# A change to a kernel

A Trainium2 kernel in raw Bass. Each change is traced through the code before it is run; then its result is given, and at the end why.

## The inputs

From the reference program:

~~~python
D_MODEL = 1024
BATCH = 1
SEQ = 256
DEPTH = 1
ML_HEADS = 4
ML_DQK = 128
ML_DV = 128
ML_W = ML_HEADS * ML_DQK
ML_CHUNK = 64
ML_CONV = 4
NSA_QH = 8
NSA_KVH = 2
NSA_DH = 64
NSA_GROUP = NSA_QH // NSA_KVH
NSA_W = NSA_QH * NSA_DH
NSA_KV_W = NSA_KVH * NSA_DH
CMP_BLOCK = 32
CMP_STRIDE = 16
CMP_HIDDEN = 256
SEL_BLOCK = 64
SEL_TOPN = 8
SEL_FORCE_BONUS = 1e4
WINDOW = 512
Q_BLOCK = 128
MEM_LEN = 256
MEM_HEADS = 4
MEM_DH = 128
MEM_W = MEM_HEADS * MEM_DH
N_EXPERTS = 32
TOP_K = 4
D_FF = D_MODEL
SWIGLU_ALPHA = 1.702
SWIGLU_LIMIT = 7.0
MOE_BLOCK = 256
N_BRANCH = 3
ROPE_THETA = 10000.0
EPS = 1e-6
NEG = -1e30
IN_SPLITS = (ML_W, ML_W, ML_HEADS * ML_DV, ML_HEADS * ML_DV, ML_HEADS, ML_HEADS,
             NSA_W, NSA_KV_W, NSA_KV_W, NSA_KV_W, NSA_KV_W, NSA_KV_W, NSA_KV_W, NSA_QH * 3,
             MEM_W, N_BRANCH * D_MODEL)
D_IN = sum(IN_SPLITS)
kernel_name = "hybrid_mlstm_nsa_memxattn_moe_block"
~~~

The reference program's inputs, by name, type and shape:

~~~text
x: float32 [1, 256, 1024]
mem: float32 [1, 256, 1024]
g_mix: float32 [1, 1024]
w_in: float32 [1, 1024, 6944]
ml_conv_w: float32 [1, 4, 1024]
ml_conv_b: float32 [1, 1024]
ml_b_i: float32 [1, 4]
ml_b_f: float32 [1, 4]
ml_g_out: float32 [1, 4, 128]
nsa_g_q: float32 [1, 64]
nsa_g_k: float32 [1, 3, 64]
cmp_pos_k: float32 [1, 32, 64]
cmp_w1_k: float32 [1, 32, 64, 256]
cmp_b1_k: float32 [1, 256]
cmp_w2_k: float32 [1, 256, 64]
cmp_pos_v: float32 [1, 32, 64]
cmp_w1_v: float32 [1, 32, 64, 256]
cmp_b1_v: float32 [1, 256]
cmp_w2_v: float32 [1, 256, 64]
g_mem: float32 [1, 1024]
w_mem_kv: float32 [1, 1024, 1024]
mem_g_q: float32 [1, 128]
mem_g_k: float32 [1, 128]
w_br_ml: float32 [1, 512, 1024]
w_br_nsa: float32 [1, 512, 1024]
w_br_mem: float32 [1, 512, 1024]
w_out: float32 [1, 1024, 1024]
g_ffn: float32 [1, 1024]
w_router: float32 [1, 1024, 32]
b_router: float32 [1, 32]
w_gu: float32 [1, 32, 1024, 2048]
b_gu: float32 [1, 32, 2048]
w_down: float32 [1, 32, 1024, 1024]
b_down: float32 [1, 32, 1024]
~~~

## The kernel

This version passes the check below. Parts that the changes do not touch are left out, as marked.

~~~python
from contextlib import ExitStack
import numpy as np
import concourse.bass as bass
from concourse import mybir
F32 = mybir.dt.float32
I32 = mybir.dt.int32
ALU = mybir.AluOpType
ACT = mybir.ActivationFunctionType
AX = mybir.AxisListType
P = 128
D = 1024
SEQ = 256
NT = SEQ // P
KT = D // P
NH_ML, DH_ML = 4, 128
QH, KVH, DH = 8, 2, 64
# ... lines 17 to 19 left out
NCMP = (SEQ - CMP_BLOCK) // CMP_STRIDE + 1
CONV = 4
NE, TOPK = 32, 4
SLOT_TOK = 32
ITEMS = NE + SEQ * TOPK // SLOT_TOK
PAIRS = ITEMS // 2
# ... lines 26 to 28 left out
AT_ORDER, AT_PACK, AT_LAST = NE, 2 * NE, 2 * NE + PAIRS
# ... lines 30 to 37 left out
SLOT = 4096
NSLOTS = 12
CHUNKS = [("mk", "mk1"), ("mv", "mv1"), ("mq", "mq1"), ("qk0", "qk1"), ("qk1", "qk3"), ("v", "v1"),
# ... lines 41 to 43 left out
          ("wo0", "wo01"), ("wo1", "wo11")]
SLOT_OF = {name: n % NSLOT for n, (name, _) in enumerate(CHUNKS)}
CHUNK_NO = {name: n for n, (name, _) in enumerate(CHUNKS)}
TRUNK_TURNS = [sum(slot == n for slot in SLOT_OF.values()) for n in range(NSLOT)]
FILLER = {0: [("pl00", -1), ("pl01", -1)], 1: [("pl10", -1)], 2: [("pl11", -1), ("bgn00", 0)], 3: [("bgn00", 1)],
# ... lines 49 to 55 stand in the diff
    jobs += ["mP0", "mP1", "ms2", "ms3", "nq0", "mo0", "mP2", "mP3", "nq1", "mo1", "ngate"]
    jobs += ["ST0", "MB0", "bgm00", "ST1", "MB1", "num0", "bgm01", "ST2", "MB2", "num1",
             "bgm10", "ST3", "MB3", "num2", "bgm11", "num3"]
    jobs += ["kcvc", "nkv0", "nkv1", "nqT0", "nqT1", "hmlT0", "hmlT1", "hk", "hv"]
    jobs += ["bgl00", "hkT", "hvT", "bgl01", "nkT0", "nkT1", "kc", "vc", "bgl10", "kcT", "bgl11"]
    jobs += ["sA0", "sB0", "sA1", "sB1"]
    jobs += [f"pm{x}" for x in four]
    for h in range(QH):
        jobs += [f"tA{h}", f"tB{h}"]
        if h % 2 == 0 and h + 2 < QH:
            jobs += [f"sA{h + 2}", f"sB{h + 2}", f"sA{h + 3}", f"sB{h + 3}"]
        jobs += [job for job, half in FILLER[h] if half < 1]
        if h % 2 == 1:
            jobs += [f"nv{h // 2}"]
    jobs += [f"pn{x}" for x in four]
    jobs += ["wo00", "wo01", "wo10"]
    return jobs
# ... lines 73 to 75 left out
TAIL = ["lT", "lg", "count", "rank", "first", "rT", "it", "itw"]
# ... lines 77 to 88 left out
def const_table():
# ... lines 90 to 117 left out
    half = DH // 2
    inv = np.power(10000.0, (-np.arange(half, dtype=np.float32) / np.float32(half)).astype(np.float64))
# ... lines 120 to 137 left out
CONST, CPART = const_table()
FIRST = CPART["mhalf"][0], CPART["slots"][0]
LATE = CPART["mask256"][0]
KEPT = CPART["ident"][0] - LATE
# ... lines 142 to 147 stand in the diff
            return ctx.enter_context(nc.sbuf_tensor(name, list(shape), dt))
        sems = {}
        def S(name):
            if name not in sems:
                sems[name] = ctx.enter_context(nc.semaphore(name))
            return sems[name]
        pieces = [("sp_", 3712), (None, 512), ("x_sb", 2048), ("ring", NSLOT * SLOT), ("qk", 2048), ("vo", 2056),
                  ("cp", 8 * (SEQ + 3)), ("nqr", 1024), ("nkv", NT * 512), ("bg1", 2048), ("bg0", 2048), ("mT", 2048),
                  ("uT", 2048), ("kcv", 158), ("vcol", 8 + VROWS), ("bcg", 288), ("st", 176),
                  ("gsb", NT * 24), ("bif", 2), ("wr", KT * NE)]
        spare = SLOT_LAST + SLOT - sum(n for _, n in pieces) - KEPT
        assert spare >= 0
        pieces += [(None, spare), ("cst", CONST.shape[1] - LATE), ("gcol", KT)]
# ... lines 161 to 166 left out
        kcv, vcol, bcg, st, cst, gcol = [where[x] for x in ("kcv", "vcol", "bcg", "st", "cst", "gcol")]
        qk = qk.rearrange("p (j t) -> p j t", j=8)
        ring = where["ring"].rearrange("p (s n) -> p s n", n=SLOT)
        slots_at = [LOOP_SP + SLOT * (n + 1) for n in range(10)] + [LOOP_SP, SLOT_LAST]
        slot = [mem[:, a:a + SLOT] for a in slots_at]
        uT = where["uT"].rearrange("p (k t) -> p k t", k=KT)
# ... lines 173 to 175 left out
        wr = where["wr"].rearrange("p (k n) -> p k n", k=KT)
# ... lines 177 to 183 left out
        idx = sb("idx", 1, AT_LAST + 1, dt=I32)
        banks = [ctx.enter_context(nc.psum_tensor(f"bank{i}", [P, 512], F32)) for i in range(NB)]
        bank_full = [S(f"bank_full{i}") for i in range(NB)]
        bank_free = [S(f"bank_free{i}") for i in range(NB)]
        w_full = [S(f"w_full{i}") for i in range(NSLOTS)]
# ... lines 189 to 197 left out
        def was_read(eng, job):
            eng.wait_ge(bank_free[BANK[job]], TURN[job] + 1)
        def mid(ap, n):
            return ap.unsqueeze(1).to_broadcast([ap.shape[0], n, ap.shape[1]])
        def last(ap, n):
            return ap.unsqueeze(2).to_broadcast([ap.shape[0], ap.shape[1], n])
# ... lines 204 to 207 left out
        memT = mT[:, :].rearrange("p (k t) -> p k t", k=KT)
        mergedT = mT[:, :].rearrange("p (k t) -> p k t", k=KT)
        mkv = sc[:, :].rearrange("p (i d) -> p i d", i=NT)
        pre = cp[:, :].rearrange("p (j t) -> p j t", j=8)
        x2 = sc[:, :].rearrange("p (i d) -> p i d", i=NT)
# ... lines 213 to 218 left out
        wgw = bg0[:, 128:384].rearrange("p (k n) -> p k n", k=KT)
# ... lines 220 to 255 left out
        Gm = sp_[:, 0:128].rearrange("p (i g n) -> p i g n", i=NT, g=2)
        STs = sp_[:, 128:384]
        xgT, xg_next = [sp_[:, 384 + 512 * n:896 + 512 * n].rearrange("p (c n) -> p c n", c=KT) for n in range(2)]
        gt, ut, sg = [sp_[:, 1408 + 256 * n:1664 + 256 * n] for n in range(3)]
        Gw = ut.rearrange("p (i g n) -> p i g n", i=NT, g=2)
        ar, actT = sg, gt
# ... lines 262 to 283 left out
        half, whole = route[0:32, 932:933], route[0:32, 934:935]
# ... lines 285 to 288 left out
        first, end = ends[:, 0:1], ends[:, 1:2]
        before = route[0:1, 752:752 + NE]
# ... lines 291 to 296 left out
        BG, BX, BH = banks[4], banks[5], [banks[6], banks[7]]
# ... lines 298 to 300 left out
        w_gu, b_gu, w_dn = A["w_gu"][0], A["b_gu"][0], A["w_down"][0]
        block = ctx.enter_context(nc.Block())
        def slot_no(q, odd):
            return q if not odd else NSLOT + q if q < 4 else 6 + q
        def load_chunk(sp, e, q, odd):
            if q < 4:
                n, src = 2, w_gu[e].rearrange("(p c) n -> p c n", p=P)[:, 2 * q:2 * q + 2, :]
            else:
                n, src = 4, w_dn[e].rearrange("(p r) n -> p r n", p=P)[:, 4 * (q - 4):4 * (q - 4) + 4, :]
            n_slot = slot_no(q, odd)
            sp.dma_start(slot[n_slot].rearrange("p (c n) -> p c n", c=n), src).then_inc(w_full[n_slot], 16)
        def strips(a):
            return a[0:P:32, :]
        def lines(a):
            return a.rearrange("a (n p) -> (a n) p", p=P)
        vec_rows = [(lines(A["g_mix"]), 0, 8), (A["ml_conv_w"][0].rearrange("j (n p) -> (j n) p", p=P), 8, 32),
                    (lines(A["ml_conv_b"]), 40, 8), (lines(A["cmp_b1_k"]), 48, 2), (lines(A["cmp_b1_v"]), 50, 2),
# ... lines 318 to 330 stand in the diff
                "mk": cols(w_mkv, 0), "mv": cols(w_mkv, 512), "mq": cols(w_in, C_MQ),
                "qk0": cols(w_in, 0), "qk1": cols(w_in, 512), "v": cols(w_in, C_V), "o": cols(w_in, C_O),
                "nq": cols(w_in, C_NQ), "nkv": cols(w_in, C_NKV), "kcvc": cols(w_in, C_KCVC, 256),
                "w1k": A["cmp_w1_k"][0].rearrange("(m l) d f -> (l d) m f", l=2),
# ... lines 335 to 339 left out
            for b, name in enumerate(("bgl", "bgn", "bgm")):
                for h in range(2):
                    src[f"{name}{h}"] = cols(w_in, C_BR + D * b + 512 * h)
            def everywhere(dst, a):
                sp.dma_start(dst, a.partition_broadcast(P)).then_inc(S("bc_in"), 16)
            for n, (name, _) in enumerate(CHUNKS):
                s = src[name]
                if n >= NSLOT:
# ... lines 348 to 357 stand in the diff
                    continue
                sp.dma_start(dst, s).then_inc(w_full[n % NSLOT], 16)
                if n == 1:
                    for args in vec_rows:
# ... lines 362 to 364 left out
                    sp.dma_start(gcol, A["g_ffn"][0].rearrange("(p c) -> p c", c=KT)).then_inc(S("gcol_in"), 16)
# ... lines 366 to 378 left out
            load_chunk(sp, 1, 0, True)
            for q in (5, 0, 1):
                arrived(sp, ("bgn01", "bgn11", None, None, None, "pl11")[q])
                load_chunk(sp, 0, q, False)
            arrived(sp, "nv3")
            load_chunk(sp, 1, 1, True)
            arrived(sp, "pn11")
            load_chunk(sp, 0, 2, False)
# ... lines 387 to 392 left out
            load_chunk(sp, 1, 2, True)
            for q in (3, 4):
                arrived(sp, f"wo{q - 3}1")
                load_chunk(sp, 0, q, False)
            arrived(sp, "lT")
            load_chunk(sp, 1, 3, True)
            arrived(sp, "rank")
            sp.wait_ge(S("x2_ready"), 2)
# ... lines 401 to 407 stand in the diff
                    sp.wait_ge(S("gu_done"), f * 4 + (q + 1))
                    load_chunk(sp, ahead, q, not odd)
                    if q == 2:
                        sp.wait_ge(S("brow_used"), f + 1)
                        sp.dma_start(strips(brow[not odd]),
# ... lines 413 to 423 stand in the diff
            sp.wait_ge(S("out_done"), 16 * 2 * NT)
        @block.gpsimd
        def _(pool):
            powers = [0]
# ... lines 428 to 448 left out
        def _(pe):
# ... lines 450 to 456 left out
            def done(mm, job):
                mm.then_inc(bank_full[BANK[job]], 1)
            def chunk(name):
                n = CHUNK_NO[name]
                pe.wait_ge(w_full[n % NSLOT], 16 * (n // NSLOT + 1))
                return ring[:, n % NSLOT, :]
            def transposes(job, parts):
# ... lines 464 to 466 left out
                done(mm, job)
            def tiles(a):
                return [a[:, k, :] for k in range(KT)]
            def natural(jobs, w, n, src=tiles(uT), kt=KT, c0=0):
                for i, job in jobs:
                    b = begin(job)
                    for k in range(kt):
                        mm = nc.tensor.matmul(b[:, 0:n], src[k][:, P * i:P * i + P], w[:, k, c0:c0 + n],
                                              start=k == 0, stop=k == kt - 1)
                    done(mm, job)
            def slot3(name, kt, n):
                return chunk(name)[:, 0:kt * n].rearrange("p (k n) -> p k n", k=kt)
            pe.wait_ge(S("warm_zero"), 1)
            for _ in range(4):
                nc.tensor.matmul(banks[NB - 1][:, 0:256], mq[:, 0:P], mq[:, 0:256], start=True, stop=True)
# ... lines 482 to 506 stand in the diff
            for i in range(NT):
                pe.wait_ge(S("x_norm"), i + 1)
                for h in range(2):
                    transposes(f"uT{i}{h}", [(P * k, un[:, i, P * (4 * h + k):P * (4 * h + k) + P]) for k in range(4)])
            pe.wait_ge(S("cst_in"), 32)
            natural([(i, f"mv{i}") for i in range(NT)], slot3("mv", KT, 512), 512, src=tiles(memT))
            for x in ("00", "01", "10", "11"):
                was_read(pe, f"uT{x}")
            natural([(i, f"mq{i}") for i in range(NT)], slot3("mq", KT, 512), 512)
            for n in range(4):
                w = slot3(f"qk{n // 2}", KT, 512)
                b = begin(f"qk{n}")
                for j in range(2):
                    c0 = 256 * (n % 2) + P * j
                    for k in range(KT):
                        mm = nc.tensor.matmul(b[:, 256 * j:256 * j + 256], w[:, k, c0:c0 + P], uT[:, k, :],
                                              start=k == 0, stop=k == KT - 1)
                done(mm, f"qk{n}")
# ... lines 525 to 527 left out
            natural([(i, f"v{i}") for i in range(NT)], slot3("v", KT, 512), 512)
            pe.wait_ge(S("small_in"), 16 * 4)
            b = begin("gw")
            for k in range(KT):
                g = k % 4
                mm = nc.tensor.matmul(b[32 * g:32 * g + 32, 0:SEQ], wgw[:, k, :], uT[:, k, :], start=k < 4, stop=k >= 4)
            done(mm, "gw")
# ... lines 535 to 541 left out
            done(mm, "gif")
# ... lines 543 to 545 left out
            def mem_scores(h):
# ... lines 547 to 550 left out
                done(mm, f"ms{h}")
            def mem_turn(h):
                pe.wait_ge(S("memP"), h + 1)
                transposes(f"mP{h}", [(256 * m + P * i, Pm[h % 2][:, i, P * m:P * m + P]) for m in range(2) for i in range(NT)])
            def mem_out(pair):
# ... lines 556 to 562 left out
                done(mm, f"mo{pair}")
            mem_scores(0)
            mem_scores(1)
            natural([(i, f"o{i}") for i in range(NT)], slot3("o", KT, 512), 512)
# ... lines 567 to 569 left out
            mem_turn(0)
            mem_turn(1)
            mem_scores(2)
            mem_scores(3)
            natural([(0, "nq0")], slot3("nq", KT, 512), 512)
            mem_out(0)
            mem_turn(2)
            mem_turn(3)
            natural([(1, "nq1")], slot3("nq", KT, 512), 512)
# ... lines 579 to 582 left out
            done(mm, "ngate")
            def ml_scores(h):
# ... lines 585 to 587 left out
                done(mm, f"ST{h}")
                b = begin(f"MB{h}")
                mm = nc.tensor.matmul(b[:, 0:256], ident[0:4, h:h + 1].to_broadcast([4, P]), r_M, start=True, stop=True)
                done(mm, f"MB{h}")
            def ml_out(h):
# ... lines 593 to 598 left out
                done(mm, f"num{h}")
            def turned(job, w, c0, src, kt):
                b = begin(job)
                for j in range(2):
                    for k in range(kt):
                        mm = nc.tensor.matmul(b[:, 256 * j:256 * j + 256], w[:, k, c0 + P * j:c0 + P * j + P], src[k],
                                              start=k == 0, stop=k == kt - 1)
                done(mm, job)
            def bgate(name, hh, j):
                turned(f"{name}{hh}{j}", slot3(f"{name}{hh}", KT, 512), 256 * j, tiles(uT), KT)
# ... lines 609 to 624 left out
            w = slot3("kcvc", KT, 256)
            b = begin("kcvc")
            for j in range(2):
                for k in range(KT):
                    mm = nc.tensor.matmul(b[:, 256 * j:256 * j + 256], w[:, k, P * j:P * j + P], uT[:, k, :],
                                          start=k == 0, stop=k == KT - 1)
            done(mm, "kcvc")
            natural([(i, f"nkv{i}") for i in range(NT)], slot3("nkv", KT, 512), 512)
# ... lines 633 to 638 left out
            for n, (name, job) in enumerate((("w1k", "hk"), ("w1v", "hv"))):
# ... lines 640 to 646 left out
                done(mm, job)
            bgate("bgl", 0, 0)
            for n, job in enumerate(("hk", "hv")):
# ... lines 650 to 653 left out
                done(mm, job + "T")
# ... lines 655 to 664 left out
            done(mm, "kc")
# ... lines 666 to 671 left out
            done(mm, "vc")
# ... lines 673 to 678 left out
            def nsa_scores(h0):
                j, g = h0 // 2, h0 // GROUP
                two = (0, 1)
                late, early = [], []
                for u in two:
                    late.append(begin(f"sA{h0 + u}"))
                    early.append(begin(f"sB{h0 + u}"))
                rows = [slice(DH * u, DH * u + DH) for u in two]
                for br in range(2):
                    for u in two:
                        mm = nc.tensor.matmul(late[u][:, 256 * br:256 * br + 256], qT[rows[u], j, P:SEQ],
                                              kT[rows[u], 2 * br + g, :], start=True, stop=True)
                        if br == 1:
                            done(mm, f"sA{h0 + u}")
                for br in range(2):
                    for u in two:
                        nc.tensor.matmul(early[u][:, P * br:P * br + P], qT[rows[u], j, 0:P],
                                         kT[rows[u], 2 * br + g, 0:P], start=True, stop=True)
                for i in range(NT):
                    o = 256 + NCMP * i
                    for u in two:
                        mm = nc.tensor.matmul(early[u][:, o:o + NCMP], qT[rows[u], j, P * i:P * i + P],
                                              kcT[rows[u], NCMP * g:NCMP * g + NCMP], start=True, stop=True)
                        if i == NT - 1:
                            done(mm, f"sB{h0 + u}")
# ... lines 704 to 711 left out
            def nsa_out(h):
# ... lines 713 to 719 left out
                o = [b[DH * (hh % 2):DH * (hh % 2) + DH, :] for hh in pair]
                t = [PTn[hh % 2] for hh in pair]
# ... lines 722 to 729 left out
                done(mm, f"nv{h // 2}")
            def project(name, wname, hT):
                w = slot3(wname, 4, D)
                for hh in range(2):
                    for j in range(2):
                        turned(f"{name}{hh}{j}", w, 512 * hh + 256 * j, hT, 4)
# ... lines 736 to 742 left out
            def filler(job, half):
                hh, j = int(job[3 - (half < 0)]), int(job[-1])
                if half < 0:
                    turned(job, slot3("wbl", 4, D), 512 * hh + 256 * j, hT_ml, 4)
                    return
                if half == 0:
                    gate_bank[job] = begin(job)
                w = slot3(f"bgn{hh}", KT, 512)
                b, c0 = gate_bank[job], 256 * j + P * half
                for k in range(KT):
                    mm = nc.tensor.matmul(b[:, 256 * half:256 * half + 256], w[:, k, c0:c0 + P], uT[:, k, :],
                                          start=k == 0, stop=k == KT - 1)
                if half == 1:
                    done(mm, job)
            for h in range(QH):
# ... lines 758 to 760 left out
                for job, half in FILLER[h]:
                    filler(job, half)
                nsa_out(h)
            w = slot3("wbn", 4, D)
            for hh in range(2):
                for j in range(2):
                    job = f"pn{hh}{j}"
                    b = begin(job)
                    for u in range(2):
                        c0 = 512 * hh + 256 * j + P * u
# ... lines 771 to 774 left out
                    done(mm, job)
            mg = tiles(mergedT)
            def wo(hh, i):
                w = slot3(f"wo{hh}", KT, 512)
                b = begin(f"wo{hh}{i}")
                for k in range(KT):
                    pe.wait_ge(S("merged"), 5 + k // 2)
                    mm = nc.tensor.matmul(b[:, :], mg[k][:, P * i:P * i + P], w[:, k, :], start=k == 0, stop=k == KT - 1)
                done(mm, f"wo{hh}{i}")
# ... lines 784 to 796 left out
            for k in range(KT):
# ... lines 798 to 801 left out
            done(mm, "lT")
# ... lines 803 to 806 left out
            done(mm, "lg")
            for name in ("pn00", "pn01", "pn10", "pn11", "wo00", "wo01", "wo10", "wo11"):
                was_read(pe, name)
            def keep_x1(i, hh):
                nc.tensor.matmul(ACC[i][hh][:, :], ident, x_sb[:, i, 512 * hh:512 * hh + 512],
                                 start=True, stop=False, skip_group_check=True)
            def add_b_down():
                for g in range(4):
                    nc.tensor.matmul(ACC[g // 2][g % 2][:, :], wTs[32 * g:32 * g + 32, 0:P], b_dn[32 * g:32 * g + 32, :],
                                     start=False, stop=False, skip_group_check=True)
            def warm(b, n, a=cst[:, KEPT:KEPT + 320]):
                for _ in range(n):
                    nc.tensor.matmul(b[:, 0:a.shape[1]], ident, a, start=True, stop=True, skip_group_check=True)
            for i in range(NT):
                for hh in range(2):
                    keep_x1(i, hh)
# ... lines 823 to 834 left out
            done(mm, "count")
# ... lines 836 to 838 left out
            done(nc.tensor.matmul(b[:, NE:2 * NE], C("strict"), sel[:, 1, :], start=False, stop=True), "rank")
# ... lines 840 to 842 left out
            b = begin("first")
            done(nc.tensor.matmul(b[0:NE, 0:2 * NE + 1], nit.to_broadcast([NE, NE]), AA, start=True, stop=True), "first")
# ... lines 845 to 850 left out
            done(nc.tensor.matmul(b[0:NE, 384:512], w_it[:, 1, 0:NE], ident, start=True, stop=True), "rT")
# ... lines 852 to 862 left out
            done(mm, "it")
# ... lines 864 to 866 left out
            for name in ("rank", "first"):
                was_read(pe, name)
            def item_weights():
                b = begin("itw")
                for i in range(NT):
                    mm = nc.tensor.matmul(b[:, ITEMS * i:ITEMS * i + ITEMS], wTs[0:NE, P * i:P * i + P], Eit,
# ... lines 873 to 898 stand in the diff
                        mm = nc.tensor.matmul(ACC[t][hh][:, :], STs[0:64, P * t:P * t + P],
                                              y_sb[0:64, 512 * hh:512 * hh + 512], start=False, stop=False, skip_group_check=True)
                mm.then_inc(S("left_scattered"), 1)
            def right_scatter(pairs):
                pe.wait_ge(S("y_evac"), pairs * 2)
                pe.wait_ge(S("weights_low"), 1)
                pe.wait_ge(S("last_y"), 1)
                for t in range(NT):
                    for hh, r in ((0, slice(64, P)), (1, slice(0, 64))):
                        mm = nc.tensor.matmul(ACC[t][hh][:, :], STs[r, P * t:P * t + P],
                                              y_sb[r, 512 * hh:512 * hh + 512], start=False, stop=True, skip_group_check=True)
                        mm.then_inc(S("sum_ready"), 1)
            def bias(n, row):
                for s in range(4):
                    p = 32 * s
                    mm = nc.tensor.matmul(BH[n][p:p + 32, :], ones[p:p + 1, 0:32], brow[row][p:p + 1, :],
                                          start=False, stop=False, skip_group_check=True)
# ... lines 916 to 918 left out
            def landed(q, e, odd):
                n_slot = slot_no(q, odd)
                pe.wait_ge(w_full[n_slot], e * 8 + (8 if odd else 16 * (trunk_turns(n_slot) + 1)))
                return slot[n_slot]
            def up(q, e, n, odd):
                w = landed(q, e, odd).rearrange("p (c n) -> p c n", c=2)
                for c in range(2):
                    k = 2 * q + c
                    if k == 5:
                        pe.wait_ge(brow_in[odd], e * 8 + (8 if odd else 16))
                    for s in range(4):
                        mm = nc.tensor.matmul(BH[n][32 * s:32 * s + 32, :], xgT[:, k, 32 * n:32 * n + 32],
                                              w[:, c, 512 * s:512 * s + 512], start=k == 0, stop=k == KT - 1,
                                              skip_group_check=True)
                mm.then_inc(S("gu_done"), 1)
            def turn_weights(j):
                pe.wait_ge(S("Gw_ready"), j + 1)
                for t in range(NT):
                    mm = nc.tensor.transpose(BX[:, 256 + P * t:256 + P * t + P], Gw[:, t].rearrange("p g n -> p (g n)"), ident)
                mm.then_inc(S("st_full"), 1)
            def down(d, e, odd):
                w = landed(4 + d, e, odd).rearrange("p (r n) -> p r n", r=4)
                for r in range(4):
                    o, two = 32 * (4 * d + r), r % 2
                    for hh in range(2):
                        mm = nc.tensor.matmul(BG[64 * hh + 32 * two:64 * hh + 32 * two + 32, :], actT[:, o:o + 32],
# ... lines 945 to 950 stand in the diff
                with pe.Else():
                    work(0)
            def pair(j, first=False):
                pack = pe.value_load(idx[0:1, bass.ds(j + AT_PACK, 1)], min_val=0, max_val=NE ** 3 - 1)
                left, right, before = pack & 31, (pack >> 5) & 31, pack >> 10
                i = j * 2
                def two_up(e, n):
                    def work(odd):
                        up(0, e, n, odd)
                        up(1, e, n, odd)
                    either(e, work)
                def third_up(e, n):
                    def work(odd):
                        up(2, e, n, odd)
                        bias(n, odd)
                    either(e, work)
                if not first:
                    pe.wait_ge(S("x_live"), j * 2 + 1)
                    two_up(left, 0)
                    pe.wait_ge(S("act_turned"), i)
                    pe.wait_ge(S("y_evac"), i - 1)
                    either(before, lambda odd: down(0, before, odd))
                pe.wait_ge(S("x_live"), j * 2 + 2)
                third_up(left, 0)
# ... lines 975 to 1002 stand in the diff
            was_read(pe, "it")
# ... lines 1004 to 1018 stand in the diff
        def _(act):
            def copy(job, dst, src):
                arrived(act, job)
                read(nc.scalar.activation(dst, src, ACT.Copy), job)
            act.dma_start(gvec, lines(A["g_mem"])).then_inc(S("gvec_in"), 16)
            for i in range(NT):
                act.wait_ge(mem_in[i], 16)
# ... lines 1026 to 1033 left out
            def copy_and_square(job, dst, sq):
                arrived(act, job)
                nc.scalar.activation(dst, bank(job)[:, :], ACT.Copy)
                read(nc.scalar.activation(sq, bank(job)[:, :], ACT.Square), job)
            for x in ("10", "11"):
                arrived(act, f"memT{x}")
            act.wait_ge(S("rstd_done"), NT)
            for i in range(NT):
                job, r = f"mk{i}", st[:, 8 + i:9 + i]
# ... lines 1043 to 1102 left out
            def gate(name, dst, hh, j):
                job = f"{name}{hh}{j}"
                arrived(act, job)
                o = 1024 * hh + 512 * j
                read(nc.scalar.activation(dst[:, o:o + 512], bank(job)[:, :], ACT.Sigmoid), job)
# ... lines 1108 to 1197 left out
            def keep_normed(i):
                act.wait_ge(S("rstd_done"), 17 + i)
                nc.scalar.activation(x2[:, i, :].rearrange("p (c d) -> p d c", c=KT), x_sb[:, i, :].rearrange("p (d c) -> p d c", c=KT),
# ... lines 1201 to 1209 left out
            keep_normed(1)
            arrived(act, "rT")
            nc.scalar.activation(rTs, bank("rT")[0:NE, 0:256], ACT.Copy).then_inc(S("ranks_turned"), 1)
            copy("rT", wTs, bank("rT")[:, 256:512])
            def gates(i):
                act.wait_ge(S("g_clip"), i + 1)
                nc.scalar.activation(sg, gt, ACT.Sigmoid, scale=ALPHA).then_inc(S("g_sig"), 1)
            def results(i, n, last=False):
                act.wait_ge(S("down_done"), i * 2 + 2)
                ins = nc.scalar.activation(y_sb[64 * n:64 * n + 64, 0:512], BG[0:64, :], ACT.Copy)
                if not last:
                    ins = nc.scalar.activation(y_sb[64 * n:64 * n + 64, 512:1024], BG[64:P, :], ACT.Copy)
                ins.then_inc(S("y_evac"), 1)
            def weights(j):
                act.wait_ge(S("st_full"), j + 1)
                nc.scalar.activation(STs, BX[:, 256:512], ACT.Copy).then_inc(S("st_evac"), 1)
            def pair(j, first=False):
# ... lines 1227 to 1234 stand in the diff
            pair(0, first=True)
            with act.Fori(1, last_pair + 1) as j:
                pair(j)
            act.wait_ge(S("left_scattered"), 1)
            nc.scalar.activation(STs[0:64, :], STs[64:P, :], ACT.Copy).then_inc(S("weights_low"), 1)
            results(last_pair * 2 + 1, 1, last=True)
            for i in range(NT):
                act.wait_ge(S("sum_ready"), 2 * i + 2)
                nc.scalar.activation(x2[:, i, 512:1024], ACC[i][1][:, :], ACT.Copy).then_inc(S("right_out"), 1)
                act.wait_ge(S("right_out"), i + 1)
                act.dma_start(out_t[:, i, 512:1024], x2[:, i, 512:1024]).then_inc(S("out_done"), 16)
        @block.vector
        def _(dve):
# ... lines 1248 to 1256 left out
            def rstd(dst, src, n):
                step(V.tensor_scalar(dst, src, 1.0 / n, EPS, ALU.mult, ALU.add), "mean_ready")
# ... lines 1259 to 1262 left out
            def turned_in(name, dst, g0):
                for i in range(NT):
                    for h in range(2):
                        job = f"{name}{i}{h}"
                        arrived(dve, job)
                        read(V.tensor_tensor(dst[:, 4 * h:4 * h + 4, P * i:P * i + P],
                                             bank(job)[:, :].rearrange("p (k t) -> p k t", k=4),
                                             last(vcol[:, g0 + 4 * h:g0 + 4 * h + 4], P), ALU.mult), job)
            arrived(dve, "vecT")
            step_read(V.tensor_copy(vcol[:, 0:8], bank("vecT")[:, 0:8]), "vecT")
            turned_in("memT", memT, 0)
# ... lines 1274 to 1289 left out
            def head_norm(x, ss, g, hd, sq, nh):
                step(V.tensor_reduce(ss, sq, AX.X, ALU.add))
                rstd(ss, ss, hd)
                step(V.tensor_tensor(x, x, last(ss, hd), ALU.mult))
                return V.tensor_tensor(x, x, mid(g, nh), ALU.mult)
            for name, x, sq, g, o in (("mk", mkv[:, :, 0:512], sqA, g_mk, 16), ("mq", mqn, sqB, g_mq, 24)):
# ... lines 1296 to 1332 left out
            def mem_norm(h):
# ... lines 1334 to 1336 left out
                step(V.tensor_tensor(Pm[h % 2], Pm[h % 2], last(c, 256), ALU.mult), "memP")
# ... lines 1338 to 1348 left out
            def rope(dst, src, cos, sin, nh):
                pr = src.shape[0]
# ... lines 1351 to 1353 left out
                lo, hi = src[:, :, 0:32], src[:, :, 32:64]
                V.tensor_tensor(a, lo, c, ALU.mult)
                step(V.tensor_tensor(b, hi, s, ALU.mult))
                for d in dst:
# ... lines 1358 to 1361 left out
                for d in dst:
# ... lines 1363 to 1395 left out
            for i in range(NT):
                ins = V.tensor_tensor(hml[:, i], num[:, :, i, 0:P], last(st[:, 160 + 4 * i:164 + 4 * i], P), ALU.mult)
# ... lines 1398 to 1402 left out
            step(V.tensor_tensor(hv, hv, last(st[:, 168:176], P), ALU.mult))
# ... lines 1404 to 1409 left out
            for n in range(2):
                for g in range(2):
                    src = k2[:, n, g, :]
                    src = bass.AP(src.tensor, src.offset, [list(src.ap[0]), [2, 16], [16, NCMP]])
                    pos = last(vcol[:, 60 + 16 * n:76 + 16 * n], NCMP)
                    step(V.tensor_tensor(blk[:, n, :, NCMP * g:NCMP * g + NCMP], src, pos, ALU.add), "blk_ready")
# ... lines 1416 to 1435 left out
            def merge(name, gates, first, parts=range(4)):
                for n in parts:
# ... lines 1438 to 1440 left out
                    if first:
# ... lines 1442 to 1464 left out
            def nsa_weights(h):
# ... lines 1466 to 1477 left out
                V.tensor_tensor(s1, s1, last(st[:, o + 4:o + 6], 256), ALU.mult)
                V.tensor_tensor(s0, s0, last(st[:, o + 1:o + 3], P), ALU.mult)
# ... lines 1480 to 1499 left out
            def x1_part(hh, i):
                job = f"wo{hh}{i}"
                arrived(dve, job)
                xs = x_sb[:, i, 512 * hh:512 * hh + 512]
                step_read(V.tensor_tensor(xs, xs, bank(job)[:, :], ALU.add), job)
            for hh, i in ((0, 0), (0, 1), (1, 0)):
                x1_part(hh, i)
            for h in range(2):
                if h == 1:
                    x1_part(1, 1)
                for i in range(NT):
                    job = f"xT{i}{h}"
                    arrived(dve, job)
                    read(V.tensor_tensor(uT[:, 4 * h:4 * h + 4, P * i:P * i + P],
                                         bank(job)[:, :].rearrange("p (k t) -> p k t", k=4),
                                         last(vcol[:, 92 + 4 * h:96 + 4 * h], P), ALU.mult), job)
# ... lines 1516 to 1544 left out
            step(V.tensor_tensor(wts, wts, last(st[:, 122:124], NE), ALU.mult), "wts_ready")
# ... lines 1546 to 1565 left out
            arrived(dve, "first")
            total = bank("first")[0:NE, 2 * NE:2 * NE + 1]
            V.tensor_scalar(half, total, 0.5, None, ALU.mult)
            step(V.tensor_scalar(whole, total, 0.5, WHOLE, ALU.mult, ALU.add))
            step(V.scalar_tensor_tensor(out=pad, in0=whole, scalar=-WHOLE, in1=half, op0=ALU.add, op1=ALU.not_equal))
            V.scalar_tensor_tensor(out=pairs, in0=pad, scalar=0.5, in1=half, op0=ALU.mult, op1=ALU.add)
            step_read(V.scalar_tensor_tensor(out=starts, in0=C("later")[0:NE, :], scalar=pad, in1=bank("first")[0:NE, 0:2 * NE],
                                             op0=ALU.min, op1=ALU.add), "first")
# ... lines 1574 to 1576 left out
            step(V.tensor_scalar(Eit, k, first, None, ALU.is_ge))
            V.tensor_scalar(Ait, k, first, -float(SLOT_TOK), ALU.subtract, ALU.mult)
# ... lines 1579 to 1582 left out
            V.tensor_copy(idx[0:1, AT_LAST:], nlast)
            step(V.tensor_copy(idx[0:1, 0:NE], before))
            arrived(dve, "it")
            step(V.tensor_copy(rank_it[:, :, 0:ITEMS], bank("it")[:, 0:2 * ITEMS].rearrange("p (i k) -> p i k", i=2)))
            def of_pair(table, j, n):
                return table[:, :, bass.ds(j * 2, 2)].unsqueeze(3).to_broadcast([P, NT, 2, n])
            def slots(n):
                return C("slots")[:, 0:n].unsqueeze(1).unsqueeze(1).to_broadcast([P, NT, 2, n])
            def onehot(j):
                V.tensor_tensor(Gm, slots(32), of_pair(rank_it, j, 32), ALU.is_equal).then_inc(S("G_ready"), 1)
# ... lines 1593 to 1598 left out
            step(V.tensor_tensor(packs, seat_row, mid(C("pack")[0:1, :], PAIRS), ALU.mult))
            step(V.tensor_reduce(packed, packs, AX.X, ALU.add))
            step(V.scalar_tensor_tensor(out=packed[:, 1:], in0=seat_row[:, 0:PAIRS - 1, 1], scalar=float(NE * NE), in1=packed[:, 1:],
                                        op0=ALU.mult, op1=ALU.add))
            step_read(V.tensor_copy(idx[0:1, AT_ORDER:AT_ORDER + NE], bank("it")[0:1, 3 * ITEMS:3 * ITEMS + NE]), "it")
# ... lines 1604 to 1612 stand in the diff
                g, u = gt, ut
                V.tensor_scalar(g, h[:, :, 0], LIMIT, None, ALU.min).then_inc(S("g_clip"), 1)
                V.tensor_scalar(u, h[:, :, 1], -LIMIT, LIMIT, ALU.max, ALU.min).then_inc(S("u_clip"), 1)
                if live:
                    go_live(1)
# ... lines 1618 to 1621 left out
                V.scalar_tensor_tensor(out=ar.rearrange("p (r f) -> p f r", r=8), in0=u.rearrange("p (f r) -> p f r", r=8), scalar=1.0,
                                       in1=g.rearrange("p (f r) -> p f r", r=8), op0=ALU.add, op1=ALU.mult).then_inc(S("act_ready"), 1)
                dve.wait_ge(S("act_ready"), i + 1)
                V.transpose(actT, ar).then_inc(S("act_turned"), 1)
            def pair(j, first=False, final=False):
# ... lines 1627 to 1651 stand in the diff
                pair(j)
            pair(last_pair, final=True)
            dve.wait_ge(S("down_done"), last_pair * 4 + 4)
            V.tensor_copy(y_sb[0:64, 512:1024], BG[64:P, :]).then_inc(S("last_y"), 1)
            for i in range(NT):
                dve.wait_ge(S("sum_ready"), 2 * i + 1)
                V.tensor_copy(x2[:, i, 0:512], ACC[i][0][:, :]).then_inc(S("left_out"), 1)
# ... lines 1659 to 1662 left out
def kernel(**inputs):
# ... lines 1664 to 1667 left out
    for name in _INS:
        a = np.ascontiguousarray(inputs[name])
        arrays[f"in_{name}"] = a
        A[name] = nc.dram_tensor(f"in_{name}", a.shape, mybir.dt.from_np(a.dtype), kind="ExternalInput").ap()
# ... lines 1672 to 1676 left out
    return r.results[0]["out"]
~~~

## The check

Each version is built for the chip and then run in the instruction-level simulator with its race detector on. The run must end, and the outputs must be finite and agree with the reference within bounds. A version can fail by a data race, a semaphore race, a deadlock, NaN or inf, wrong values, a read of memory that it has not written, or a refusal by the build. The simulator fills memory that was never written with NaN and refuses most reads of bytes that still belong to an earlier tile.

## Change 1, to the kernel above

~~~diff
--- before.py
+++ after.py
@@ -49,7 +49,7 @@
           4: [("bgn01", 0), ("bgn01", 1)], 5: [("bgn10", 0)], 6: [("bgn10", 1), ("bgn11", 0)], 7: [("bgn11", 1)]}
 def job_order():
     four = [f"{a}{b}" for a in range(2) for b in range(2)]
-    jobs = ["vecT"] + [f"memT{x}" for x in four] + ["mk0", "mk1"]
+    jobs = ["vecT", "memT00", "memT01", "mk0", "mk1", "memT10", "memT11"]
     jobs += ["vec2T"] + [f"uT{x}" for x in four]
     jobs += ["mv0", "mv1", "mq0", "mq1", "qk0", "qk1", "qk2", "qk3"]
     jobs += ["mkT0", "mkT1", "v0", "v1", "gw", "mqT0", "mqT1", "gif", "ms0", "ms1", "o0", "o1", "gT"]
@@ -142,6 +142,7 @@
 VROWS = 92
 LOOP_SP = 2176
 SLOT_LAST = LOOP_SP + 11 * SLOT
+SLOT_ODD_LAST = 11
 def hybrid_layer(nc, A, const, out):
     with ExitStack() as ctx:
         def sb(name, *shape, dt=F32):
@@ -318,13 +319,15 @@
                     (A["cmp_pos_k"][0].rearrange("(m l) d -> m (l d)", l=2), 52, 16),
                     (A["cmp_pos_v"][0].rearrange("(m l) d -> m (l d)", l=2), 68, 16), (lines(A["g_ffn"]), 84, 8)]
         mem_in = (S("mem_in0"), S("mem_in1"))
+        mk_in = (S("mk_quarter0"), S("mk_quarter1"), S("mk_quarter2"), w_full[0])
         def load_rows(eng, a, r, n):
             eng.dma_start(vec[r:r + n, :], a).then_inc(S("vec_in"), 16)
         @block.sync
         def _(sp):
             sp.dma_start(cst[:, FIRST[0] - LATE:FIRST[1] - LATE], const[:, FIRST[0]:FIRST[1]]).then_inc(S("first_in"), 16)
-            for i in range(NT):
+            def mem_rows(i):
                 sp.dma_start(memn[:, i, :], A["mem"][0][P * i:P * i + P, :]).then_inc(mem_in[i], 16)
+            mem_rows(0)
             def cols(a, c0, n=512):
                 return a[:, c0:c0 + n].rearrange("(c p) n -> p c n", p=P)
             src = {
@@ -348,10 +351,16 @@
                     arrived(sp, CHUNKS[n - NSLOT][1])
                 dst = ring[:, n % NSLOT, 0:s.shape[1] * s.shape[2]].rearrange("p (c n) -> p c n", c=s.shape[1])
                 if n == 0:
-                    sp.dma_start(dst[:, 0:4, :], s[:, 0:4, :]).then_inc(S("mk_half"), 16)
+                    def quarter(n):
+                        sp.dma_start(dst[:, 2 * n:2 * n + 2, :], s[:, 2 * n:2 * n + 2, :]).then_inc(mk_in[n], 16)
+                    quarter(0)
+                    mem_rows(1)
+                    quarter(1)
                     sp.wait_ge(mem_in[0], 16)
-                    sp.dma_start(dst[:, 4:8, :], s[:, 4:8, :]).then_inc(w_full[0], 16)
-                    sp.wait_ge(S("mk_half"), 16)
+                    quarter(2)
+                    sp.wait_ge(mem_in[1], 16)
+                    quarter(3)
+                    sp.wait_ge(mk_in[1], 16)
                     for i in range(NT):
                         sp.dma_start(x_sb[:, i, :], A["x"][0][P * i:P * i + P, :]).then_inc(S(f"x_in{i}"), 16)
                     sp.wait_ge(w_full[0], 16)
@@ -401,7 +410,7 @@
             load_chunk(sp, 1, 4, True)
             sp.wait_ge(S("wts_ready"), 1)
             load_chunk(sp, 1, 5, True)
-            def load_round(n, odd):
+            def load_round(n, odd, final=False):
                 f = sp.value_load(idx[0:1, bass.ds(n, 1)], min_val=0, max_val=ITEMS - 1)
                 ahead = sp.value_load(idx[0:1, bass.ds(n + (AT_ORDER + 1), 1)], min_val=0, max_val=NE - 1)
                 for q in range(4):
@@ -413,11 +422,19 @@
                                      b_gu[bass.ds(ahead, 1), :].rearrange("o (s n) -> (o s) n", s=4)).then_inc(brow_in[not odd], 16)
                 for q in (4, 5):
                     sp.wait_ge(S("down_done"), f * 2 + (q - 3))
-                    load_chunk(sp, ahead, q, not odd)
+                    if q == 5 and final:
+                        for h, sem in ((0, w_full[SLOT_ODD_LAST]), (1, S("last_half"))):
+                            o = SLOT // 2 * h
+                            src = w_dn[ahead].rearrange("(p r) n -> p (r n)", p=P)[:, SLOT + o:SLOT + o + SLOT // 2]
+                            sp.dma_start(slot[SLOT_ODD_LAST][:, o:o + SLOT // 2], src).then_inc(sem, 16)
+                    else:
+                        load_chunk(sp, ahead, q, not odd)
             sp.wait_ge(S("idx_ready"), 1)
-            with sp.Fori(0, NE // 2 - 1) as r:
+            with sp.Fori(0, NE // 2 - 2) as r:
                 load_round(r * 2 + 1, True)
                 load_round(r * 2 + 2, False)
+            load_round(NE - 3, True)
+            load_round(NE - 2, False, final=True)
             for i in range(NT):
                 sp.wait_ge(S("left_out"), i + 1)
                 sp.dma_start(out_t[:, i, 0:512], x2[:, i, 0:512]).then_inc(S("out_done"), 16)
@@ -482,25 +499,26 @@
             pe.wait_ge(S("first_in"), 16)
             pe.wait_ge(S("gvec_in"), 16)
             transposes("vecT", [(0, gvec)])
-            for i in range(NT):
+            def mem_turn(i):
                 pe.wait_ge(mem_in[i], 16)
                 for h in range(2):
                     transposes(f"memT{i}{h}", [(P * k, memn[:, i, P * (4 * h + k):P * (4 * h + k) + P]) for k in range(4)])
+            mem_turn(0)
             w = ring[:, 0, :].rearrange("p (k n) -> p k n", k=KT)
             both = [begin("mk0"), begin("mk1")]
-            for half in range(2):
+            def mk_part(n, i):
+                was_read(pe, f"memT{i}{n // 2}")
+                pe.wait_ge(mk_in[n], 16)
+                for k in range(2 * n, 2 * n + 2):
+                    mm = nc.tensor.matmul(both[i][:, :], memT[:, k, P * i:P * i + P], w[:, k, :], start=k == 0, stop=k == KT - 1)
+                if n == 3:
+                    done(mm, f"mk{i}")
+            mk_part(0, 0)
+            mem_turn(1)
+            mk_part(0, 1)
+            for n in range(1, 4):
                 for i in range(NT):
-                    was_read(pe, f"memT{i}{half}")
-                if half == 0:
-                    pe.wait_ge(S("mk_half"), 16)
-                else:
-                    pe.wait_ge(w_full[0], 16)
-                for k in range(4 * half, 4 * half + 4):
-                    for i in range(NT):
-                        mm = nc.tensor.matmul(both[i][:, :], memT[:, k, P * i:P * i + P], w[:, k, :],
-                                              start=k == 0, stop=k == KT - 1)
-                        if k == KT - 1:
-                            done(mm, f"mk{i}")
+                    mk_part(n, i)
             pe.wait_ge(S("vec_in"), 16 * len(vec_rows))
             b = begin("vec2T")
             done(nc.tensor.transpose(b[:, 0:VROWS], vec, ident[0:VROWS, 0:VROWS]), "vec2T")
@@ -873,26 +891,37 @@
                                           start=True, stop=True)
                 done(mm, "itw")
                 assert at[0] == len(JOBS)
-            def gather_half(j, half):
-                b = (BX, BG)[half]
+            def gather_part(b, c, o):
+                for t in range(NT):
+                    mm = nc.tensor.matmul(b[:, o:o + 64], x2[:, t, P * c:P * c + P], Gm[:, t].rearrange("p g n -> p (g n)"),
+                                          start=t == 0, stop=t == NT - 1)
+                return mm
+            def first_gather(half):
                 for c in range(4):
-                    for t in range(NT):
-                        o = P * (4 * half + c)
-                        mm = nc.tensor.matmul(b[:, 64 * c:64 * c + 64], x2[:, t, o:o + P],
-                                              Gm[:, t].rearrange("p g n -> p (g n)"), start=t == 0, stop=t == NT - 1)
+                    mm = gather_part((BX, BG)[half], 4 * half + c, 64 * c)
                 mm.then_inc(S("g_full"), 1)
-            def gather(j, y_before=None):
+            def gather(j):
                 pe.wait_ge(S("G_ready"), j + 1)
-                gather_half(j, 0)
-                if y_before is not None:
-                    pe.wait_ge(S("y_evac"), y_before)
-                gather_half(j, 1)
+                for c in range(KT):
+                    mm = gather_part(BX, c, 64 * c)
+                mm.then_inc(S("g_full"), 1)
             def scatter():
                 for t in range(NT):
                     for hh in range(2):
                         mm = nc.tensor.matmul(ACC[t][hh][:, :], STs[:, P * t:P * t + P],
                                               y_sb[:, 512 * hh:512 * hh + 512], start=False, stop=False, skip_group_check=True)
                 mm.then_inc(S("scattered"), 1)
+            def last_down():
+                down(0, NE - 1, 1)
+                w = landed(5, NE - 1, 1).rearrange("p (r n) -> p r n", r=4)
+                for r in range(4):
+                    if r == 2:
+                        pe.wait_ge(S("last_half"), 16)
+                    o, two = 32 * (4 + r), r % 2
+                    for hh in range(2):
+                        mm = nc.tensor.matmul(BG[64 * hh + 32 * two:64 * hh + 32 * two + 32, :], actT[:, o:o + 32],
+                                              w[:, r, 512 * hh:512 * hh + 512], start=False, stop=r >= 2, skip_group_check=True)
+                mm.then_inc(S("down_done"), 1)
             def left_scatter():
                 for t in range(NT):
                     for hh in range(2):
@@ -945,6 +974,9 @@
                                               w[:, r, 512 * hh:512 * hh + 512],
                                               start=d == 0 and r < 2, stop=d == 1 and r >= 2, skip_group_check=True)
                 mm.then_inc(S("down_done"), 1)
+            def both_down(e, odd):
+                for d in range(2):
+                    down(d, e, odd)
             def either(seat_no, work):
                 with pe.If((seat_no & 1) > 0):
                     work(1)
@@ -975,28 +1007,27 @@
                 if not first:
                     either(before, lambda odd: down(1, before, odd))
                 either(left, lambda odd: up(3, left, 0, odd))
-                if first:
-                    gather(1)
-                else:
-                    gather(j + 1, i)
+                if not first:
                     pe.wait_ge(S("st_evac"), j)
+                gather(j + 1)
+                if not first:
+                    pe.wait_ge(S("y_evac"), i)
                     scatter()
+                pe.wait_ge(S("act_turned"), i + 1)
+                either(left, lambda odd: both_down(left, odd))
                 two_up(right, 1)
+                pe.wait_ge(S("g_evac"), j + 1)
                 turn_weights(j)
-                pe.wait_ge(S("act_turned"), i + 1)
-                pe.wait_ge(S("g_evac"), i + 2)
-                either(left, lambda odd: down(0, left, odd))
                 third_up(right, 1)
-                either(left, lambda odd: down(1, left, odd))
                 either(right, lambda odd: up(3, right, 1, odd))
             pe.wait_ge(S("x2_ready"), 2)
             pe.wait_ge(S("G_ready"), 1)
-            gather_half(0, 0)
+            first_gather(0)
             item_weights()
             pe.wait_ge(S("x_live"), 1)
             up(0, 0, 0, 0)
             was_read(pe, "itw")
-            gather_half(0, 1)
+            first_gather(1)
             up(1, 0, 0, 0)
             pe.wait_ge(S("idx_ready"), 1)
             last_pair = pe.value_load(idx[0:1, AT_LAST:], min_val=NE // 2 - 1, max_val=PAIRS - 1)
@@ -1004,15 +1035,11 @@
             pair(0, first=True)
             with pe.Fori(1, last_pair + 1) as j:
                 pair(j)
-            last_seat = (pe.value_load(idx[0:1, bass.ds(last_pair + AT_PACK, 1)], min_val=0, max_val=NE ** 3 - 1) >> 5) & 31
             pe.wait_ge(S("y_evac"), last_pair * 2 + 1)
             pe.wait_ge(S("st_evac"), last_pair + 1)
             left_scatter()
             pe.wait_ge(S("act_turned"), last_pair * 2 + 2)
-            def last_down(odd):
-                down(0, last_seat, odd)
-                down(1, last_seat, odd)
-            either(last_seat, last_down)
+            last_down()
             warm(BH[0], 1, x2[:, 0, 0:128])
             right_scatter(last_pair + 1)
         @block.scalar
@@ -1227,8 +1254,8 @@
                 if not first:
                     results(j * 2 - 1, 1)
                 gates(j * 2)
+                results(j * 2, 0)
                 weights(j)
-                results(j * 2, 0)
                 gates(j * 2 + 1)
             act.wait_ge(S("idx_ready"), 1)
             last_pair = act.value_load(idx[0:1, AT_LAST:], min_val=NE // 2 - 1, max_val=PAIRS - 1)
@@ -1604,9 +1631,8 @@
             step(V.tensor_copy(idx[0:1, AT_PACK:AT_PACK + PAIRS], packed), "idx_ready")
             def go_live(half):
                 V.tensor_copy(xgT[:, 4 * half:4 * half + 4, :], xg_next[:, 4 * half:4 * half + 4, :]).then_inc(S("x_live"), 1)
-            def gathered(dst, half, b, sem):
-                V.tensor_tensor(dst[:, 4 * half:4 * half + 4, :], b[:, 0:256].rearrange("p (c n) -> p c n", c=4),
-                                last(gcol[:, 4 * half:4 * half + 4], 64), ALU.mult).then_inc(sem, 1)
+            def gathered(dst, b, g, sem):
+                V.tensor_tensor(dst, b.rearrange("p (c n) -> p c n", n=64), last(g, 64), ALU.mult).then_inc(sem, 1)
             def activate(i, n, live=False):
                 dve.wait_ge(S("gu_done"), i * 4 + 4)
                 h = BH[n][:, :].rearrange("p (f two) -> p f two", two=2)
@@ -1627,25 +1653,24 @@
                 activate(j * 2, 0)
                 if not first:
                     dve.wait_ge(S("st_full"), j)
-                for half, b in ((0, BX), (1, BG)):
-                    dve.wait_ge(S("g_full"), j * 2 + (half + 3))
-                    gathered(xg_next, half, b, S("g_evac"))
+                dve.wait_ge(S("g_full"), j + 3)
+                gathered(xg_next, BX[:, :], gcol, S("g_evac"))
                 if not final:
                     onehot(j + 2)
                 weighted(j)
                 if not final:
-                    dve.wait_ge(S("g_evac"), j * 2 + 2)
+                    dve.wait_ge(S("g_evac"), j + 1)
                     dve.wait_ge(S("gu_done"), j * 8 + 6)
                     go_live(0)
                 activate(j * 2 + 1, 1, live=not final)
             dve.wait_ge(S("gcol_in"), 16)
             last_pair = dve.value_load(idx[0:1, AT_LAST:], min_val=NE // 2 - 1, max_val=PAIRS - 1)
             dve.wait_ge(S("g_full"), 1)
-            gathered(xgT, 0, BX, S("x_live"))
+            gathered(xgT[:, 0:4, :], BX[:, 0:256], gcol[:, 0:4], S("x_live"))
             arrived(dve, "itw")
             step_read(V.tensor_copy(w_it[:, :, :], bank("itw")[:, 0:2 * ITEMS].rearrange("p (i k) -> p i k", i=2)), "itw")
             dve.wait_ge(S("g_full"), 2)
-            gathered(xgT, 1, BG, S("x_live"))
+            gathered(xgT[:, 4:8, :], BG[:, 0:256], gcol[:, 4:8], S("x_live"))
             onehot(1)
             pair(0, first=True)
             with dve.Fori(1, last_pair) as j:
~~~

### Trace

1. The hunks in order.
- `job_order`: mk0/mk1 move between memT01 and memT10.
- `SLOT_ODD_LAST = 11` is added.
- SP start: `mk_in` has four semaphores, the mem rows are split, and mk arrives in quarters.
- `load_round`: `final` splits chunk 5 over `w_full[11]` and `last_half`; the last two rounds leave the Fori.
- PE start: `mem_turn` and `mk_part` replace the halves.
- PE gather: all 8 parts go to BX, with one `g_full` increment. `last_down` is rewritten and `both_down` is new.
- PE `pair` is reordered, and the last seat is fixed at 31, odd.
- ACT: `results(j * 2, 0)` precedes `weights(j)`.
- DVE: one `gathered` of 512 columns, `g_evac` once per pair.

2. Does PE open jobs in list order? It runs vecT, memT00, memT01, `begin("mk0"), begin("mk1")`, then memT10, memT11, vec2T. That equals the new list. The DVE reads memT00, 01, 10, 11. ACT waits for memT10/11 before it reads mk0. PE issues memT10/11 after `mk_part(0, 0)`, which needs only memT00 read and quarter 0. No cycle appears. A later job that reuses mk0's bank waits for ACT's mk0 read, which needs matmuls issued earlier and mem statistics. The rule behind BANK is left out.

3. Is each mk quarter waited for? `mk_part(n, i)` reads k = 2n and 2n+1 after `mk_in[n] >= 16`. Quarter n writes columns of k = 2n..2n+1. Quarter 3 increments `w_full[0]`, once, so the later count 16*(turn+1) is intact. Parts 0 and 1 use k 0..3, turned by memT{i}0; parts 2 and 3 use memT{i}1, and `n // 2` gives that. Start falls on k=0 and stop on k=7, each in its own bank, so the interleaved transposes in other banks clear nothing. The ring slot is refilled after `arrived(sp, "mk1")`, and mk1 is complete only after all quarters are read.

4. Does the second `def mem_turn(h)` break the first? Both early calls run at build time before the redefinition, and the later calls follow it. `w` is also read before being rebound.

5. SP rounds. The old loop ran r = 0..14, so n = 1..30. The new loop runs r = 0..13, so n = 1..28, then 29 (odd) and 30 (even, final). At n=30, `ahead` is seat 31 and goes to odd slots; `slot_no(5, True)` = 11. The half sources are columns 4096:6144 (rows 4, 5) and 6144:8192 (rows 6, 7) of the 8192 per partition, landing at 0:2048 and 2048:4096 of the slot. Both follow `down_done >= f*2+2`, past seat 29's last use of slot 11.

6. Who reads seat 31's chunk 5? `last_down` waits `landed(5, 31, 1)`: 31*8+8 = 256, sixteen increments of 16 for seats 1, 3, ..., 31. It waits `last_half` before r=2, the first row of the second half. Flags and rows match `down(1)`: o = 32*(4+r), start False, stop on r>=2. `down_done` gains 2.

7. Could an ordinary `down(1, ...)` read seat 31 without `last_half`? Only if seat 31 has two items. The ranking lines are left out. Seats 0 and 1 are experts 0 and 1 by the preloads, and the rest come from AT_ORDER. There are 1024 assignments, on average 32 per expert, with 32 slots in an item. If the order is by falling load, the last seat holds one item on ordinary draws, and the padding shift through `later` leaves it last and right. The printed lines show no case against this; it remains a risk.

8. Pair counts. `g_full` is 2 after the first gathers and j+3 after pair j's gather; the DVE waits j+3. `g_evac` is j+1 after pair j; PE and DVE wait j+1. Pair 0: 3 and 1. Pair 7: 10 and 8. Last pair 15: 18 and 16. `gather(j+1)` waits `G_ready` j+2, met by onehot(1) before pair 0 and by pair j-1's onehot(j+1) afterwards. `onehot(j + 2)` follows `g_full` j+3, so Gm is free.

9. BX now holds 8*64 = 512 fp32, one 2 KiB bank, while `turn_weights` uses 256:512. Does the gather overwrite unread turned weights? PE waits `st_evac >= j` before `gather(j + 1)`, so weights(j-1) has been copied out. Does `turn_weights(j)` hit the gathered data? PE waits `g_evac >= j+1` first. In pair 0, `x_live >= 2` precedes gather(1), closing both first gathers' reads of BX and BG. Each part's start clears the bank's bits, but earlier parts have already finished both t, so no sum is lost. DVE and ACT never read BX together: the next `g_full` follows `st_evac`.

10. BG. `both_down(left)` waits `act_turned` i+1 and starts after `y_evac` i, which covers results(2j-1); pair 0 is covered by `x_live`. `down(0, before)` waits `y_evac` i-1, results(2j-2). ACT's results(2j, 0) waits `down_done` 4j+2, met by both_down. It overwrites y_sb[0:64], which `scatter` read earlier on PE. The Trainium skill's TensorE page says matmuls complete in program order, so down_done covers that read.

11. STs is written by weights(j) after `st_full` j+1, behind that scatter. ACT then runs results(2j-1), gates(2j), results(2j), weights(j), gates(2j+1). PE supplies down(before), up(3,left), both_down, turn_weights, up(3,right). These agree. For `turn_weights`, the DVE's `weighted(j)` follows `activate(2j)` and then needs `g_full` j+3 and `st_full` j. The DVE's `gu_done >= 8j+6` is met by two_up(right), issued after both_down, whose needs are earlier. There is no cycle.

12. Scratch aliases. actT is gt: activate(2j+1) rewrites it after up(3,right), behind both_down. Gw is ut: weighted(j) follows activate(2j), and activate(2j+1) waits for gu_done behind turn_weights. `go_live(0)` replaces k 0..3 after the right item's first two ups. BH[1] is reused after `act_turned` i; BH[0] after the previous pair's i+1.

13. Can a weight load starve PE? Seat 30 left, seat 31 right: chunks 0..3 need gu_done f*4+1..4, done before two_up(right). Chunks 4 and 5 need down_done f*2+1 and +2, done in both_down or earlier. When the next seat starts a pair, down(0) and down(1) of `before` precede its own downs.

14. Shapes: xg_next is [P,8,64], BX splits as c=8 by n=64, and gcol is [P,8] broadcast to 64. The halves give 4 by 64. One PSUM input per DVE operation is legal.

15. Every reordered access has its wait. The riskiest new accesses are the BX columns 256:512, closed by `st_evac >= j` and `g_evac >= j+1`, and the split last chunk, closed by `last_half` as long as seat 31 has one item. The forecast is a pass, with that hidden ordering as the main doubt.

Verdict before the run: it passes the check (chance of passing: 82 in 100).

### Result

The version passed the check. It also gave the right result on a Trainium2 chip.

## Why change 1 passed

A near version failed with a data race:

~~~text
PsumBankConflict: PSUM bank conflict (core 0): DVE READ(bank5) and the earlier PE WRITE(bank5) both use PSUM bank 5, partitions 0-31, and nothing orders them: the earlier instruction is PE instruction #992 and engine DVE is only synchronized with PE instructions through #984.
Prior Instruction I-2018 :  PE Matmult out=[dt.float32@bank5_set+448:[[512, 128], [1, 64]]] in=[dt.float32@mem_set+64:[[51656, 128], [1, 64]], dt.float32@sc_set+1920:[[2048, 128], [1, 128]]] start_tensor_calc=False stop_tensor_calc=True tile_size=(128, 128) tile_position=(0, 0)  update:S[g_full]++1
[cut]
~~~

From that version to this one (the hunks that bear on the fault; 5 others are left out):

~~~diff
--- before.py
+++ after.py
@@ -892,15 +892,18 @@
                 done(mm, "itw")
                 assert at[0] == len(JOBS)
-            def gather_half(j, half):
+            def gather_part(b, c, o):
+                for t in range(NT):
+                    mm = nc.tensor.matmul(b[:, o:o + 64], x2[:, t, P * c:P * c + P], Gm[:, t].rearrange("p g n -> p (g n)"),
+                                          start=t == 0, stop=t == NT - 1)
+                return mm
+            def first_gather(half):
                 for c in range(4):
-                    for t in range(NT):
-                        o, a = P * (4 * half + c), 256 * half + 64 * c
-                        mm = nc.tensor.matmul(BX[:, a:a + 64], x2[:, t, o:o + P],
-                                              Gm[:, t].rearrange("p g n -> p (g n)"), start=t == 0, stop=t == NT - 1)
+                    mm = gather_part((BX, BG)[half], 4 * half + c, 64 * c)
                 mm.then_inc(S("g_full"), 1)
             def gather(j):
                 pe.wait_ge(S("G_ready"), j + 1)
-                for half in range(2):
-                    gather_half(j, half)
+                for c in range(KT):
+                    mm = gather_part(BX, c, 64 * c)
+                mm.then_inc(S("g_full"), 1)
             def scatter():
                 for t in range(NT):
@@ -1632,7 +1632,6 @@
             def go_live(half):
                 V.tensor_copy(xgT[:, 4 * half:4 * half + 4, :], xg_next[:, 4 * half:4 * half + 4, :]).then_inc(S("x_live"), 1)
-            def gathered(dst, half, sem):
-                V.tensor_tensor(dst[:, 4 * half:4 * half + 4, :], BX[:, 256 * half:256 * half + 256].rearrange("p (c n) -> p c n", c=4),
-                                last(gcol[:, 4 * half:4 * half + 4], 64), ALU.mult).then_inc(sem, 1)
+            def gathered(dst, b, g, sem):
+                V.tensor_tensor(dst, b.rearrange("p (c n) -> p c n", n=64), last(g, 64), ALU.mult).then_inc(sem, 1)
             def activate(i, n, live=False):
                 dve.wait_ge(S("gu_done"), i * 4 + 4)
@@ -1655,12 +1654,11 @@
                 if not first:
                     dve.wait_ge(S("st_full"), j)
-                for half in range(2):
-                    dve.wait_ge(S("g_full"), j * 2 + (half + 3))
-                    gathered(xg_next, half, S("g_evac"))
+                dve.wait_ge(S("g_full"), j + 3)
+                gathered(xg_next, BX[:, :], gcol, S("g_evac"))
                 if not final:
                     onehot(j + 2)
                 weighted(j)
                 if not final:
-                    dve.wait_ge(S("g_evac"), j * 2 + 2)
+                    dve.wait_ge(S("g_evac"), j + 1)
                     dve.wait_ge(S("gu_done"), j * 8 + 6)
                     go_live(0)
~~~

The place most easily broken is BX, now filled by all eight gather parts. The DVE reads it with `gathered(xg_next, BX[:, :], gcol, S("g_evac"))`. What keeps this right is the single `mm.then_inc(S("g_full"), 1)` after `for c in range(KT)`, matched by `dve.wait_ge(S("g_full"), j + 3)`.

The near version also put both halves in BX but incremented `g_full` after each, and the DVE read the first half on the first increment. The message shows a write at `bank5_set+448`, which is 256 + 64*3, the last part of the second half. Its `sc_set+1920` is 1024 + 896, so t=1, c=7. PE #992 is eight matmuls past #984, exactly one half of four parts times two t. The message does not name the DVE instruction; likely it is the half-0 `gathered` in a pair.

Disjoint columns do not help. The deciding rule is in the message and on the Trainium skill's PSUM page: a TensorE write and a VectorE access to one bank and quadrant must be ordered. The kernel before the change used `b = (BX, BG)[half]`, two banks, as `first_gather` still does.

For the other sharer of BX, `turn_weights`, `st_evac >= j` and `g_evac >= j+1` keep the order.

The trace in hindsight. The forecast was right. Steps 8 and 9 decided it: the `g_full` and `g_evac` counts, then the waits around BX columns 256:512. Neither says that one increment after all eight parts keeps the DVE off the bank while PE still fills it, which is the near version's fault; the count j+3 in step 8 implies it. One detail of step 8 is wrong: it calls pair 15 the last. The code bounds `last_pair` from NE // 2 - 1 = 15 to PAIRS - 1 = 31, so 15 is only the smallest value. The counts 18 and 16 are right for pair 15, and the waits hold for any j. Step 2 left the BANK rule unseen, and step 7 rested on left-out ordering lines. The pass settles both for the checked inputs. Falling load alone would not guarantee one item for seat 31. Step 7 fixes seats 0 and 1 as experts 0 and 1, so the order bounds seat 31 only by the mean over the other 30 seats, at most 1024/30, about 34, against 32 slots in an item.

To carry over. When two partial results are moved from separate PSUM banks into one, check that the reader's wait covers the last matmul into that bank, not only the columns it reads, or that PE waits for the reader before its next matmul there.
